# A change to a kernel

A Trainium2 kernel in Tile. Each change is traced through the code before it is run; then its result is given, and at the end why.

## The inputs

From the reference program:

~~~python
D_MODEL = 1024
BATCH = 1
SEQ = 256
DEPTH = 2
PL_DIM = 256
EPS = 1e-6
A_WIDTH = 512
A_GROUPS = 8
CONV_W = 3
SB_HEADS = 8
SB_HEAD_DIM = 64
SB_WIDTH = SB_HEADS * SB_HEAD_DIM
Q_BLOCK = 128
IN_EVEN = 3 * A_WIDTH + 3 * SB_WIDTH
MIX_EVEN = A_WIDTH + SB_WIDTH
C_WIDTH = 2048
C_GROUPS = 8
C_GROUP_DIM = C_WIDTH // C_GROUPS
CHUNK = 128
N_GROUPS = 4
EXP_PER_GROUP = 8
N_EXPERTS = N_GROUPS * EXP_PER_GROUP
TOP_K = 2
D_EXPERT = 256
N_EVEN = (DEPTH + 1) // 2
N_ODD = DEPTH // 2
kernel_name = "hybrid_conv_stickbreak_gmlp_hmoe"
_drawn_inputs = setup_inputs
def setup_inputs(seed: int = 0) -> dict:
    key = jax.random.key(seed)
    ks = jax.random.split(key, 24)
    D = D_MODEL
    return {
        "x": _nrm(ks[0], (BATCH, SEQ, D), 1.0),
        "p": _nrm(ks[1], (DEPTH, BATCH, SEQ, PL_DIM), 1.0),
        "norm_mix": _gain(ks[2], (DEPTH, D)),
        "norm_ffn": _gain(ks[3], (DEPTH, D)),
        "norm_pl": _gain(ks[4], (DEPTH, D)),
        "final_norm": _gain(ks[5], (D,)),
        "w_in_even": _nrm(ks[6], (N_EVEN, D, IN_EVEN), D ** -0.5),
        "conv_w_even": _nrm(ks[7], (N_EVEN, CONV_W, A_WIDTH), CONV_W ** -0.5),
        "w_out_even": _nrm(ks[8], (N_EVEN, MIX_EVEN, D), MIX_EVEN ** -0.5),
        "w_in_odd": _nrm(ks[9], (N_ODD, D, 2 * C_WIDTH), D ** -0.5),
        "g_v_odd": _gain(ks[10], (N_ODD, C_WIDTH)),
        "w_s_odd": _nrm(ks[11], (N_ODD, C_GROUPS, CHUNK, CHUNK), CHUNK ** -0.5),
        "b_s_odd": 1.0 + _nrm(ks[12], (N_ODD, C_GROUPS, CHUNK), 0.02),
        "w_out_odd": _nrm(ks[13], (N_ODD, C_WIDTH, D), C_WIDTH ** -0.5),
        "router_c": _nrm(ks[14], (DEPTH, D, N_GROUPS), D ** -0.5),
        "router_c_b": _nrm(ks[15], (DEPTH, N_GROUPS), 0.01),
        "router_f": _nrm(ks[16], (DEPTH, D, N_EXPERTS), D ** -0.5),
        "router_f_b": _nrm(ks[17], (DEPTH, N_EXPERTS), 0.01),
        "moe_w1": _nrm(ks[18], (DEPTH, N_EXPERTS, D, D_EXPERT), D ** -0.5),
        "moe_w3": _nrm(ks[19], (DEPTH, N_EXPERTS, D, D_EXPERT), D ** -0.5),
        "moe_w2": _nrm(ks[20], (DEPTH, N_EXPERTS, D_EXPERT, D), D_EXPERT ** -0.5),
        "w_pe": _nrm(ks[21], (DEPTH, PL_DIM, D), PL_DIM ** -0.5),
        "w_pg": _nrm(ks[22], (DEPTH, D, D), D ** -0.5),
    }
def setup_inputs(seed=0):
    import zlib
    import numpy as np
    out = dict(_drawn_inputs(seed))
    spreads = {}
    factors = {'norm_pl': 34.405,
     'final_norm': 7.271,
     'g_v_odd': 25.588,
     'b_s_odd': 17.959,
     'router_c_b': 24.66,
     'router_f_b': 3.669}
    for name, (base, spread) in spreads.items():
        noise = np.random.default_rng([zlib.crc32(name.encode()), seed]).standard_normal(out[name].shape)
        drawn = base * np.exp(spread * noise) if base else spread * noise
        out[name] = __import__('jax').numpy.asarray(drawn.astype(out[name].dtype))
    for name, factor in factors.items():
        out[name] = (out[name] * factor).astype(out[name].dtype)
    return out
~~~

## The kernel

This version passes the check below. Parts that the changes do not touch are left out, as marked.

~~~python
from contextlib import ExitStack
import concourse.bass as bass
import concourse.tile as tile
from concourse import mybir
from concourse.bass import ds
F32 = mybir.dt.float32
F32R = mybir.dt.float32r
BF16 = mybir.dt.bfloat16
I32 = mybir.dt.int32
AF = mybir.ActivationFunctionType
ALU = mybir.AluOpType
AX = mybir.AxisListType
P = 128
T = 256
D = 1024
KD = 8
EPS = 1e-6
NG = 4
EPG = 8
NE = 32
DE = 256
HEADS = 8
NEG = -1.0e30
BUFS = 20
SPARE = 4
HOLD = (8, 6, 8, 6)
UP_PIECES = 2
DOWN_PIECES = 2
MIX_PIECES = 1
AHEAD = 2
GROW_BUFS = 1
OVER_AT = 3
REST_AT = 3
WARM = 28
EVEN_ENG = "aadaad"
def body(tc, x, p, norm_mix, norm_ffn, norm_pl, final_norm,
         w_in_even, conv_w_even, w_out_even,
         w_in_odd, g_v_odd, w_s_odd, b_s_odd, w_out_odd,
         router_c, router_c_b, router_f, router_f_b,
         moe_w1, moe_w3, moe_w2, w_pe, w_pg, out, stop=None):
    nc = tc.nc
    ctx = ExitStack()
    ctx.enter_context(tc.manual_schedule())
    cp = ctx.enter_context(tc.tile_pool(name="cp", bufs=1))
    rawp = ctx.enter_context(tc.tile_pool(name="rawp", bufs=BUFS))
    ap_ = ctx.enter_context(tc.tile_pool(name="actp", bufs=2))
    sp_ = ctx.enter_context(tc.tile_pool(name="smallp", bufs=2))
    pp = ctx.enter_context(tc.tile_pool(name="pp", bufs=2, space=bass.MemoryType.PSUM))
    def f(a):
        return a.bitcast(F32)
    def psum(name, tag="mm", dt=F32):
        n = 1024 if tag == "y" else 512
        return pp.tile([P, n], dt, name=name, tag=tag)
    def big(name, shape, dt=F32):
        return rawp.tile(shape, dt, name=name, tag="raw")
    act_tag = {"att": "wa", "u": "wa", "sl": "wa", "ptok": "wa",
               "gt": "wb", "he": "wb",
               "hs": "wc", "yH": "wc", "gHL": "wc", "gTo": "wc",
               "rbc": "S", "rows": "ST", "grows": "ST", "jp": "S",
               "zc": "wd", "yL": "wd", "vsq": "wd", "Sov": "wd"}
    def act(name, shape, dt=F32):
        return ap_.tile(shape, dt, name=name, tag=act_tag.get(name, name),
                        bufs=1 if name == "junk" else 2)
    pairs = ("gts", "ss", "rstd", "msq")
    def small(name, shape, dt=F32):
        return sp_.tile(shape, dt, name=name, tag=name, bufs=2 if name in pairs else 1)
    loads, units = [], []
    pos = {"load": 0, "split": 0, "take": 0, "hold": HOLD[0]}
    raws = {}
    done = {}
    def add_unit(srcs, eng="a", pieces=None):
        loads.append(srcs)
        width = sum(src.shape[1] * src.shape[2] for src, _ in srcs)
        units.append((width, eng, pieces or max(MIX_PIECES, len(srcs))))
    def emit_loads():
        while (pos["load"] < len(loads)
               and len(raws) + 2 * len(done) + 1 + SPARE + pos["hold"] <= BUFS):
            i = pos["load"]
            raw = rawp.tile([P, 2048], F32, name="raw", tag="raw")
            for src, o in loads[i]:
                a, b = src.shape[1], src.shape[2]
                nc.sync.dma_start(raw[:, o:o + a * b].rearrange("p (a b) -> p a b", b=b), src)
            raws[i] = raw
            pos["load"] += 1
    def split_pieces(i, apart=False):
        width, eng, pieces = units[i]
        wh = rawp.tile([P, 2048], F32R, name="wh", tag="raw")
        wl = rawp.tile([P, 2048], F32R, name="wl", tag="raw")
        raw = raws.pop(i)
        done[i] = (wh, wl)
        def hi(j):
            c = slice(j * width // pieces, (j + 1) * width // pieces)
            if eng == "a":
                nc.scalar.copy(wh[:, c], raw[:, c])
            else:
                nc.vector.tensor_copy(wh[:, c], raw[:, c])
        def lo(j):
            c = slice(j * width // pieces, (j + 1) * width // pieces)
            nc.vector.tensor_tensor(wl[:, c], raw[:, c], f(wh[:, c]), op=ALU.subtract)
        def piece(j):
            hi(j)
            lo(j)
        if apart:
            return [(lambda j=j: hi(j), lambda j=j: lo(j)) for j in range(pieces)]
        return [lambda j=j: piece(j) for j in range(pieces)]
    def ahead(n=None, between=None):
        while pos["split"] < min(pos["take"] + (AHEAD if n is None else n), len(units)):
            for i, pc in enumerate(split_pieces(pos["split"])):
                pc()
                if i == 0 and between is not None:
                    between()
                    between = None
            pos["split"] += 1
            emit_loads()
        if between is not None:
            between()
    def take(b, defer=False, keep=False):
        i = pos["take"]
        ahead(1 if defer else AHEAD + 1)
        pos["take"] += 1
        if not keep:
            for j in [j for j in done if j < i]:
                done.pop(j)
            emit_loads()
        return [w[:, 0:units[i][0]].rearrange("p (a b) -> p a b", b=b) for w in done[i]]
    def col_chunk(w, c0, parts=1, **kw):
        v = w[:, c0:c0 + 256].rearrange("(k p) n -> p k n", p=P)
        n = KD // parts
        add_unit([(v[:, i * n:(i + 1) * n, :], i * n * 256) for i in range(parts)],
                 **kw)
    def row_chunks(w, c0, eng="aa"):
        v = w[:, c0:c0 + 512].rearrange("(k p) n -> p k n", p=P)
        for k0 in (0, 4):
            add_unit([(v[:, k0:k0 + 4, :], 0)], eng[k0 // 4])
    def out_chunk(w, kt, **kw):
        add_unit([(w.rearrange("(k p) n -> p k n", p=P)[:, kt:kt + 2, :], 0)], **kw)
    def pe_chunk(li, n):
        add_unit([(w_pe[li].rearrange("(p j) n -> p j n", j=2)[:, :, n * 512:(n + 1) * 512], 0)])
    def moe_units(li):
        for e in range(NE + 1):
            if e < NE:
                for k0 in (0, 4):
                    add_unit([(w[li, e].rearrange("(p k) n -> p k n", k=KD)[:, k0:k0 + 4, :], o)
                              for w, o in ((moe_w1, 0), (moe_w3, 1024))], pieces=UP_PIECES)
            if e == NE:
                pe_chunk(li, 1)
            if e > 0:
                add_unit([(moe_w2[li, e - 1].rearrange("(p j) n -> p j n", j=2), 0)],
                         pieces=DOWN_PIECES)
    wi, wo = w_in_even[0], w_out_even[0]
    col_chunk(wi, 1536, parts=2, eng="d")
    for c0 in (1792, 2048, 2304):
        col_chunk(wi, c0)
    row_chunks(wi, 2560)
    for i in range(2):
        for j, c0 in enumerate((0, 1024, 512)):
            col_chunk(wi, c0 + 256 * i, eng=EVEN_ENG[3 * i + j])
    EVEN_ORDER = [4, 0, 6, 2]
    for i, kt in enumerate(EVEN_ORDER):
        out_chunk(wo, kt)
    pe_chunk(0, 0)
    def layer_units(li):
        moe_units(li)
        for c0 in (0, 512):
            row_chunks(w_pg[li], c0, "da" if c0 == 0 else "aa")
    layer_units(0)
    for b in range(4):
        row_chunks(w_in_odd[0], 2048 + 512 * b)
    col_chunk(w_in_odd[0], 0)
    col_chunk(w_in_odd[0], 256)
    for i in range(8):
        out_chunk(w_out_odd[0], 2 * i)
        if i < 6:
            col_chunk(w_in_odd[0], 256 * (i + 2))
    pe_chunk(1, 0)
    layer_units(1)
    def mm3(ps, xs, ws, start, stop, between=None):
        n = len(xs)
        seq = ([(x[0], w[0]) for x, w in zip(xs, ws)] + [(x[1], w[0]) for x, w in zip(xs, ws)]
               + [(x[0], w[1]) for x, w in zip(xs, ws)])
        for i, (x, w) in enumerate(seq):
            nc.tensor.matmul(ps, x, w, start=start and i == 0, stop=stop and i == 3 * n - 1)
            if i == 2 * n - 1 and between is not None:
                between()
    h = cp.tile([P, 2, D], F32, name="h")
    def gain(row):
        g = cp.tile([P, D], F32, name="grow", tag="grow", bufs=GROW_BUFS)
        nc.gpsimd.dma_start(g, row.to_broadcast([P, D]))
        return g
    grows = act("grows", [8, P])
    rows = act("rows", [28, P])
    nc.sync.dma_start(h[:, 0], x[0, 0:P, :])
    nc.sync.dma_start(grows, norm_mix[0].rearrange("(j c) -> j c", c=P))
    nc.sync.dma_start(h[:, 1], x[0, P:T, :])
    emit_loads()
    ones_b = cp.tile([P, P], BF16, name="ones_b")
    nc.vector.memset(ones_b, 1.0)
    mhalf = cp.tile([P, 2], F32, name="mhalf")
    nc.vector.memset(mhalf, -0.5)
    jp = act("jp", [P, P])
    nc.gpsimd.iota(jp, pattern=[[1, P]], base=0, channel_multiplier=-1,
                   allow_small_or_imprecise_dtypes=True)
    ident = cp.tile([P, P], F32, name="ident")
    nc.vector.tensor_scalar(ident, jp, 0.0, None, op0=ALU.is_equal)
    ident_b = cp.tile([P, P], BF16, name="ident_b")
    nc.vector.tensor_copy(ident_b, ident)
    negmask = cp.tile([P, P], BF16, name="negmask")
    nc.vector.tensor_scalar(negmask, jp, 0.0, NEG, op0=ALU.is_le, op1=ALU.mult)
    negtri = cp.tile([P, P], F32R, name="negtri")
    nc.vector.tensor_scalar(negtri, jp, 0.0, -1.0, op0=ALU.is_le, op1=ALU.mult)
    negones = cp.tile([P, P], F32R, name="negones")
    nc.vector.tensor_scalar(negones, jp, 0.0, -1.0, op0=ALU.mult, op1=ALU.add)
    upper_b = cp.tile([P, P], BF16, name="upper_b")
    nc.vector.tensor_scalar(upper_b, jp, 0.0, None, op0=ALU.is_gt)
    causal = cp.tile([P, P], F32, name="causal")
    nc.vector.tensor_scalar(causal, jp, 0.0, None, op0=ALU.is_ge)
    slots = cp.tile([P, P], F32, name="slots")
    nc.gpsimd.iota(slots, pattern=[[1, P]], base=0, channel_multiplier=0,
                   allow_small_or_imprecise_dtypes=True)
    desc = cp.tile([P, 2, 8], F32, name="desc")
    nc.gpsimd.iota(desc, pattern=[[0, 2], [-1, 8]], base=8, channel_multiplier=0,
                   allow_small_or_imprecise_dtypes=True)
    gbase = cp.tile([P, 2, NG], F32, name="gbase")
    nc.gpsimd.iota(gbase, pattern=[[0, 2], [256, NG]], base=0, channel_multiplier=0,
                   allow_small_or_imprecise_dtypes=True)
    gbase_b = cp.tile([P, 2, NG], BF16, name="gbase_b")
    nc.vector.tensor_copy(gbase_b, gbase)
    nc.gpsimd.dma_start(rows[0:12, :], conv_w_even[0].rearrange("i (j c) -> (i j) c", c=P))
    nc.gpsimd.dma_start(rows[12:28, :], g_v_odd[0].rearrange("(j c) -> j c", c=P))
    gcols = cp.tile([P, 8], F32, name="gcols")
    cols = cp.tile([P, 28], F32, name="cols")
    conv_c, gv_c = 0, 12
    def make_cols(dst, src, n, warm=0):
        tpc = psum("tpc", "tp")
        for _ in range(warm):
            nc.tensor.matmul(tpc[:, 128:256], ones_b, ones_b, start=True, stop=True)
        nc.tensor.transpose(tpc[:, 0:n], src, ident[0:n, 0:n])
        nc.vector.tensor_copy(dst, tpc[:, 0:n])
    def router_operands(li):
        wr = cp.tile([P, KD, 36], F32, name=f"wr{li}", tag="wr")
        nc.gpsimd.dma_start(wr[:, :, 0:NG], router_c[li].rearrange("(k p) n -> p k n", p=P))
        nc.gpsimd.dma_start(wr[:, :, NG:36], router_f[li].rearrange("(k p) n -> p k n", p=P))
        br = cp.tile([P, 36], F32, name=f"br{li}", tag="br", bufs=2)
        nc.gpsimd.dma_start(br[:, 0:NG], router_c_b[li:li + 1, :].to_broadcast([P, NG]))
        nc.gpsimd.dma_start(br[:, NG:36], router_f_b[li:li + 1, :].to_broadcast([P, NE]))
        return wr, br
    class Norm:
        def __init__(self, g, gained=True):
            self.ss = small("ss", [P, 2, 2])
            self.g = g
            self.hg = big("hg", [P, 2, D]) if gained else None
            self.r = None
        def gained(self, tt, n):
            c = slice(n * 512, (n + 1) * 512)
            nc.vector.tensor_tensor(self.hg[:, tt, c], h[:, tt, c], self.g[:, c], op=ALU.mult)
        def square(self, tt, n):
            c = slice(n * 512, (n + 1) * 512)
            junk = act("junk", [P, 512], BF16)
            nc.scalar.activation(junk, h[:, tt, c], AF.Square, scale=1.0 / 32.0,
                                 accum_out=self.ss[:, tt, n:n + 1])
        def quarter(self, tt, n):
            self.gained(tt, n)
            self.square(tt, n)
        def rstd(self, tts=(0, 1)):
            if self.r is None:
                self.r = small("rstd", [P, 2])
            s = slice(tts[0], tts[-1] + 1)
            rstd_of(self.r[:, s], self.ss[:, s, 0], self.ss[:, s, 1])
            return self.r
        def rows(self):
            ps = psum("rb", "tp")
            for tt in range(2):
                nc.tensor.transpose(ps[:, tt * P:(tt + 1) * P],
                                    self.r[:, tt:tt + 1].to_broadcast([P, P]), ident)
            rb = act("rbc", [P, T])
            nc.vector.tensor_copy(rb, ps[:, 0:T])
            return rb
    def rstd_of(r, a, b):
        e = small("msq", [P, 2])[:, 0:a.shape[1]]
        nc.vector.scalar_tensor_tensor(e, a, EPS, b, op0=ALU.add, op1=ALU.add)
        nc.gpsimd.tensor_tensor(r, e, mhalf[:, 0:a.shape[1]], op=ALU.pow)
    def turn(norm, tt, n, hi, lo):
        tp = psum("tp", "tp")
        for j in range(4):
            k = 4 * n + j
            nc.tensor.transpose(tp[:, j * P:(j + 1) * P], norm.hg[:, tt, k * P:(k + 1) * P], ident)
        tv = tp.rearrange("p (k t) -> p k t", t=P)
        dh = hi[:, 4 * n:4 * n + 4, tt * P:(tt + 1) * P]
        nc.scalar.copy(dh, tv)
        nc.vector.tensor_tensor(lo[:, 4 * n:4 * n + 4, tt * P:(tt + 1) * P], tv, f(dh),
                                op=ALU.subtract)
# ... lines 292 to 309 left out
    def proj_rows(xH, xL, tag="mm", hook=None):
        pss = [psum("pr", tag)[:, 0:512] for _ in range(2)]
        for i in range(2):
            ahead()
            wh, wl = take(512, True)
            for tt in range(2):
                rows_part(pss[tt], xH, xL, wh, wl, i, tt, slice(0, 512),
                          hook if i == 0 and tt == 1 else None)
        return pss
    def rows_part(ps, xH, xL, wh, wl, i, tt, c, between=None):
        s = slice(tt * P, (tt + 1) * P)
        mm3(ps, [(xH[:, 4 * i + k, s], xL[:, 4 * i + k, s]) for k in range(4)],
            [(wh[:, k, c], wl[:, k, c]) for k in range(4)], i == 0, i == 1, between)
    def out_acc(ps, ys, first, last, after=None, more=0):
        ahead(1 if last else AHEAD + 1 + more)
        wh, wl = take(D, True)
        for n in range(2):
            c = slice(n * 512, (n + 1) * 512)
            for tt in range(2):
                s = slice(tt * P, (tt + 1) * P)
                mm3(ps[tt][:, c], [(yH[:, s], yL[:, s]) for yH, yL in ys],
                    [(wh[:, j, c], wl[:, j, c]) for j in range(2)], first, last)
                if after is not None:
                    after(tt, n)
    def add_h(ps, tt, n):
        c = slice(n * 512, (n + 1) * 512)
        nc.vector.tensor_tensor(h[:, tt, c], h[:, tt, c], ps, op=ALU.add)
    def turn_plain(norm, tt, n, hT):
        tp = psum("tp", "tp")
        for j in range(4):
            k = 4 * n + j
            nc.tensor.transpose(tp[:, j * P:(j + 1) * P], norm.hg[:, tt, k * P:(k + 1) * P], ident)
        nc.scalar.copy(hT[:, 4 * n:4 * n + 4, tt * P:(tt + 1) * P],
                       tp.rearrange("p (k t) -> p k t", t=P))
# ... lines 344 to 346 left out
        def logits(tt, n):
            for k in range(4 * n, 4 * n + 4):
                nc.tensor.matmul(lps[:, tt * 64:tt * 64 + 36], hT[:, k, tt * P:(tt + 1) * P],
                                 wr[:, k, :], start=(tt == 0 and k == 0), stop=True,
                                 skip_group_check=True)
        def after(tt, n):
            add_h(ops[tt][:, n * 512:(n + 1) * 512], tt, n)
            nxt.gained(tt, n)
            if n == 0 or tt == 0:
                nxt.square(tt, n)
            if (tt, n) == (0, 1):
                turn_plain(nxt, 0, 0, hT)
                turn_plain(nxt, 1, 0, hT)
# ... lines 360 to 373 left out
    def bt(a):
        return a.unsqueeze(1).to_broadcast([P, 2, T])
    def even_mixer(norm, late_loads):
# ... lines 377 to 388 left out
        def view(a):
            return a.rearrange("p (a t) -> p a t", t=P)
# ... lines 391 to 432 left out
        def att_z(hp):
            z = pp.tile([P, 2, 512], F32, name="z", tag="y")
# ... lines 435 to 446 left out
        def att_soft(hps):
            for hp in hps:
                sps[hp] = act("att", [P, 2, 384])
                nc.scalar.activation(sps[hp], zs[hp][:, :, 0:384], AF.Abs)
            ahead(3)
# ... lines 452 to 455 left out
            for hp in hps:
                nc.vector.scalar_tensor_tensor(sps[hp], zs[hp][:, :, 0:384], 0.0, sps[hp],
                                               op0=ALU.max, op1=ALU.add)
                x = rawp.tile([P, 2048], F32R, name="spx", tag="raw")
# ... lines 460 to 463 left out
        def att_sum(hp):
            z = zs[hp]
            for i in range(2):
                for x in xs[hp]:
                    nc.tensor.matmul(z[:, i, 0:384], negtri, x[:, i], start=False, stop=True,
                                     skip_group_check=True)
                for x in xs[hp]:
                    nc.tensor.matmul(z[:, i, 128:256], negones, x[:, i, 256:384], start=False,
                                     stop=True, skip_group_check=True)
            nc.scalar.activation(sps[hp], z[:, :, 0:384], AF.Exp)
# ... lines 474 to 502 left out
        def conv_out(bps, acc, i):
            nc.vector.tensor_tensor(acc, bps, acc, op=ALU.mult)
            nc.scalar.copy(yH[:, 2 * i:2 * i + 2, :], acc)
            nc.vector.tensor_tensor(yL[:, 2 * i:2 * i + 2, :], acc, f(yH[:, 2 * i:2 * i + 2, :]),
                                    op=ALU.subtract)
# ... lines 508 to 532 left out
        return nxt, lps, piece1, pT
    def odd_mixer(norm, xH, xL, w_sT, b_bc, make_w_sT, g_next, ptok, wr, hook):
        rb = None
        v = [big("v0", [P, 4, 512]), big("v1", [P, 4, 512])]
        ssp = small("ssp", [P, 2, 4])
        for b in range(4):
# ... lines 539 to 543 left out
            if b == 2:
                make_w_sT()
                pT = turn_p(ptok)
            for tt in range(2):
                nc.scalar.activation(v[tt][:, b, :], pss[tt], AF.Gelu_apprx_tanh,
# ... lines 549 to 553 left out
        def proj_u():
            ups = proj_cols(xH, xL)
            u = act("u", [P, 2, T])
            nc.vector.tensor_tensor(u, ups, bt(rb), op=ALU.mult)
            nc.scalar.activation(u, u, AF.Gelu_apprx_tanh)
            return u
# ... lines 560 to 604 left out
    def turn_p(ptok):
        pH = cp.tile([P, 2, T], F32R, name="pH", tag="pH")
        pL = cp.tile([P, 2, T], F32R, name="pL", tag="pL")
        for tt in range(2):
            tp = psum("tp", "tp")
            for k in range(2):
                nc.tensor.transpose(tp[:, k * P:(k + 1) * P], ptok[:, tt, k::2], ident)
            tv = tp[:, 0:256].rearrange("p (k t) -> p k t", t=P)
            dh = pH[:, :, tt * P:(tt + 1) * P]
            nc.scalar.copy(dh, tv)
            nc.vector.tensor_tensor(pL[:, :, tt * P:(tt + 1) * P], tv, f(dh), op=ALU.subtract)
        return pH, pL
    def embed(pT, wpe, pe, n, tt):
        pH, pL = pT
        wh, wl = wpe
        s = slice(tt * P, (tt + 1) * P)
        ps = psum("peps", "tp")
        mm3(ps, [(pH[:, j, s], pL[:, j, s]) for j in range(2)],
            [(wh[:, j, :], wl[:, j, :]) for j in range(2)], True, True)
        nc.scalar.copy(pe[:, tt, n * 512:(n + 1) * 512], ps)
    def moe(li, norm, lps, piece1, br, pT, g_next):
# ... lines 626 to 629 left out
        def bc(a, n):
            return a.unsqueeze(2).to_broadcast([P, 2, n])
        def first_max(vals, n, tagp):
            m = small(tagp + "m", [P, 2])
            nc.vector.tensor_reduce(m, vals, axis=AX.X, op=ALU.max)
            eq = small(tagp + "e", [P, 2, n])
            nc.vector.tensor_tensor(eq, vals, bc(m, n), op=ALU.is_equal)
            nc.vector.tensor_tensor(eq, eq, desc[:, :, 0:n], op=ALU.mult)
            fm = small(tagp + "f", [P, 2])
            nc.vector.tensor_reduce(fm, eq, axis=AX.X, op=ALU.max)
            oh = small(tagp + "o", [P, 2, n])
            nc.vector.tensor_tensor(oh, eq, bc(fm, n), op=ALU.is_equal)
            return m, oh
# ... lines 643 to 675 left out
        G = small("G", [P, 2, NG])
# ... lines 677 to 686 left out
        def select(S, gi, tt, eng=nc.vector):
            eng.tensor_scalar(S, slots, keys[:, tt, gi:gi + 1] if gi else key[:, tt:tt + 1],
                                    None, op0=ALU.is_equal)
# ... lines 690 to 692 left out
        def xg_row(k, hl):
            return xg[(2 * k + hl) // 5][:, (2 * k + hl) % 5]
        def gather(S, b, tag="tp"):
            gat = psum("gat", tag)
            for k in range(4):
                for tt in range(2):
                    nc.tensor.matmul(gat[:, k * P:(k + 1) * P], hg[:, tt, 4 * b + k::KD],
                                     f(S)[:, tt], start=(tt == 0), stop=(tt == 1))
            return gat[:, 0:512].rearrange("p (k t) -> p k t", t=P)
        def keep(gat, b):
            ks = slice(4 * b, 4 * b + 4)
            nc.scalar.copy(xg0[:, 0, ks, :], gat)
            nc.vector.tensor_tensor(xg0[:, 1, ks, :], gat, f(xg0[:, 0, ks, :]), op=ALU.subtract)
# ... lines 706 to 732 left out
        comb = cp.tile([P, 2, NG, EPG + 1], F32, name="comb", tag="comb")
        nc.vector.tensor_copy(comb[:, :, :, EPG], bc(r, NG))
        nc.vector.tensor_tensor(comb[:, :, :, 0:EPG],
                                lsel.unsqueeze(2).to_broadcast([P, 2, NG, EPG]),
                                G.unsqueeze(3).to_broadcast([P, 2, NG, EPG]), op=ALU.mult)
        keys = small("keys", [P, 2, NG])
        nc.vector.tensor_tensor(keys, bc(key, NG), gbase, op=ALU.subtract)
        rk = small("rk", [P, NG])
        nc.vector.tensor_copy(rk, rps[:, 8:12])
        def up(e, half):
            gi = e // EPG
            if half == 0:
                hps[e] = psum("hps", "mm")
            wh, wl = [w.rearrange("p (w k) n -> p w k n", w=2) for w in take(DE, True)]
            ks = range(4 * half, 4 * half + 4)
            if gi == 0:
                xs = [(xg0[:, 0, k, :], xg0[:, 1, k, :]) for k in ks]
            else:
                c = slice((gi - 1) * P, gi * P)
                xs = [(xg_row(k, 0)[:, c], xg_row(k, 1)[:, c]) for k in ks]
            mm3(hps[e].rearrange("p (w n) -> p w n", w=2), xs,
                [(wh[:, :, k, :], wl[:, :, k, :]) for k in range(4)], half == 0, half == 1)
        hs = []
        def split_hg(tt):
            if tt == 0:
                hs.extend([big("hgH", [P, 2, D], F32R), big("hgL", [P, 2, D], F32R)])
            nc.scalar.copy(hs[0][:, tt], hg[:, tt])
            nc.vector.tensor_tensor(hs[1][:, tt], hg[:, tt], f(hs[0][:, tt]), op=ALU.subtract)
        def select_rest():
            xg.extend([big("xg", [P, 5, 384], F32R) for _ in range(3)])
            last = big("xgS", [P, 3, 384], F32R)
            xg.append(last)
            S3.append(last[:, 1:3])
            for tt in range(2):
                for gi in range(1, NG):
                    select(S3[0][:, tt, (gi - 1) * P:gi * P], gi, tt, nc.gpsimd)
        def gather_rest(k):
            for hl in range(2):
                ps = psum("gat", "tp")[:, 0:384]
                for tt in range(2):
                    nc.tensor.matmul(ps, hs[hl][:, tt, k::KD], S3[0][:, tt], start=(tt == 0),
                                     stop=(tt == 1))
                nc.scalar.copy(xg_row(k, hl), ps)
        def group_rows(gi):
            state[gi] = slot_rows(S3[0][:, :, (gi - 1) * P:gi * P], gi, "gts")
        kov = small("kov", [P, 2])
        cmi = small("cmi", [P, 1], I32)
        def beyond():
            cmax = small("cmax", [P, 1])
            nc.vector.tensor_reduce(cmax, rk, axis=AX.X, op=ALU.max)
            nc.vector.tensor_copy(cmi, cmax)
            nc.vector.tensor_tensor(rsel, gbase, G, op=ALU.mult)
            nc.vector.tensor_reduce(kov, rsel, axis=AX.X, op=ALU.add)
            nc.vector.scalar_tensor_tensor(kov, key, -128.0, kov, op0=ALU.add, op1=ALU.subtract)
        def slot_rows(S, gi, name):
            ps = psum("sl", "tp")
            m = EPG + 1 if gi is not None else NG * (EPG + 1)
            for tt in range(2):
                c = comb[:, tt, gi, :] if gi is not None else comb[:, tt].rearrange("p g e -> p (g e)")
                nc.tensor.matmul(ps[:, 0:m], f(S)[:, tt], c, start=(tt == 0), stop=(tt == 1))
            for tt in range(2):
                nc.tensor.transpose(ps[:, 128 + tt * P:128 + (tt + 1) * P], f(S)[:, tt], ident)
            if gi is not None:
                gt = small(name, [P, EPG + 1])
                nc.vector.tensor_copy(gt, ps[:, 0:m])
            else:
                gt = small(name, [P, NE + 1])
                nc.vector.tensor_copy(gt[:, 0:NE].rearrange("p (g e) -> p g e", e=EPG),
                                      ps[:, 0:m].rearrange("p (g e) -> p g e", g=NG)[:, :, 0:EPG])
                nc.vector.tensor_copy(gt[:, NE:NE + 1], ps[:, EPG:EPG + 1])
            st = act("ST", [P, T], F32R)
            nc.scalar.copy(st, ps[:, 128:128 + T])
            return gt, st
        def scatter(st, oH, oL, tt, n):
            s = slice(tt * P, (tt + 1) * P)
            c = slice(n * 512, (n + 1) * 512)
            ps = psum("sc", "tp")
            nc.tensor.matmul(ps, st[:, s], oH[:, c], start=True, stop=False)
            nc.tensor.matmul(ps, st[:, s], oL[:, c], start=False, stop=True)
            add_h(ps, tt, n)
        def hidden(e, split=True):
            gts = state[e // EPG][0]
            sl = act("sl", [P, DE])
            nc.scalar.activation(sl, hps[e][:, 0:DE], AF.Silu, scale=gts[:, EPG:EPG + 1])
            he = act("he", [P, DE])
            nc.vector.scalar_tensor_tensor(he, sl, gts[:, e % EPG:e % EPG + 1],
                                           hps[e][:, DE:2 * DE], op0=ALU.mult, op1=ALU.mult)
            if split:
                ahead()
            return he
        def turn_hidden(he):
            tp = psum("htp", "tp")
            for j in range(2):
                nc.tensor.transpose(tp[:, j * P:(j + 1) * P], he[:, j::2], ident)
            gs = act("gHL", [P, 4, P], F32R)
            tv = tp[:, 0:256].rearrange("p (j t) -> p j t", t=P)
            nc.scalar.copy(gs[:, 0:2], tv)
            nc.vector.tensor_tensor(gs[:, 2:4], tv, f(gs[:, 0:2]), op=ALU.subtract)
            return gs[:, 0:2], gs[:, 2:4]
        def down(e, gH, gL, after=None, keep=False):
            gi = e // EPG
            if e % EPG == 0:
                ys[gi] = psum("yps", "y")
            wh, wl = take(D, True, keep)
            for n in range(2):
                c = slice(n * 512, (n + 1) * 512)
                mm3(ys[gi][:, c], [(gH[:, j, :], gL[:, j, :]) for j in range(2)],
                    [(wh[:, j, c], wl[:, j, c]) for j in range(2)],
                    e % EPG == 0, e % EPG == EPG - 1)
                if after is not None:
                    after(n)
        def group_out(gi, n, o):
            c = slice(n * 512, (n + 1) * 512)
            nc.scalar.copy(o[:, 0, c], ys[gi][:, c])
            nc.vector.tensor_tensor(o[:, 1, c], ys[gi][:, c], f(o[:, 0, c]), op=ALU.subtract)
        extra = []
        def pop():
            if extra:
                extra.pop(0)()
        def queue_out(gi, o):
            st = state[gi][1]
            for n in range(2):
                for tt in range(2):
                    extra.append(lambda tt=tt, n=n: scatter(st, o[:, 0], o[:, 1], tt, n))
        def overflow():
            cnt = nc.values_load(cmi[0:1, 0:1], min_val=0, max_val=T)
            with tc.If(cnt > P):
                S = act("Sov", [P, 2, P], F32R)
                for tt in range(2):
                    nc.vector.tensor_scalar(S[:, tt], slots, kov[:, tt:tt + 1], None,
                                            op0=ALU.is_equal)
                ovf = big("ovf", [P, 2, D])
                xg = ovf[:, 0].rearrange("p (k t) -> p k t", t=P)
                for b in range(2):
                    nc.scalar.copy(xg[:, 4 * b:4 * b + 4, :], gather(S, b))
                gts, st = slot_rows(S, None, "gtso")
                with tc.For_i(0, NE, 1) as ei:
                    def whole(w, k):
                        t = rawp.tile([P, 2048], F32, name="wo", tag="raw")
                        t = t.rearrange("p (a b) -> p a b", a=k)
                        nc.sync.dma_start(t, w[li, ds(ei, 1)].rearrange(
                            "o (p k) n -> p (o k) n", k=k))
                        return t
                    hp = psum("hps", "mm")
                    for i, w in enumerate((moe_w1, moe_w3)):
                        wt = whole(w, KD)
                        for k in range(KD):
                            nc.tensor.matmul(hp[:, i * DE:(i + 1) * DE], xg[:, k, :],
                                             wt[:, k, :], start=(k == 0), stop=(k == KD - 1))
                    w2 = whole(moe_w2, 2)
                    sl = act("sl", [P, DE])
                    nc.scalar.activation(sl, hp[:, 0:DE], AF.Silu, scale=gts[:, NE:NE + 1])
                    he = act("he", [P, DE])
                    nc.vector.scalar_tensor_tensor(he, sl, gts[:, ds(ei, 1)], hp[:, DE:2 * DE],
                                                   op0=ALU.mult, op1=ALU.mult)
                    tp = psum("htp", "tp")
                    for j in range(2):
                        nc.tensor.transpose(tp[:, j * P:(j + 1) * P], he[:, j::2], ident)
                    gT = act("gTo", [P, 2, P])
                    nc.vector.tensor_copy(gT, tp[:, 0:256].rearrange("p (j t) -> p j t", t=P))
                    for n in range(2):
                        c = slice(n * 512, (n + 1) * 512)
                        yp = psum("yop", "tp")
                        for j in range(2):
                            nc.tensor.matmul(yp, gT[:, j, :], w2[:, j, c], start=(j == 0),
                                             stop=(j == 1))
                        nc.scalar.copy(ovf[:, 1, c], yp)
                    for tt in range(2):
                        for n in range(2):
                            c = slice(n * 512, (n + 1) * 512)
                            ps = psum("sc", "tp")
                            nc.tensor.matmul(ps, f(st)[:, tt * P:(tt + 1) * P], ovf[:, 1, c],
                                             start=True, stop=True)
                            add_h(ps, tt, n)
        up(0, 0)
        ahead()
        up(0, 1)
        ahead()
        state[0] = slot_rows(S0, 0, "gts")
        he = {0: hidden(0, False)}
        up(1, 0)
        gHL = turn_hidden(he.pop(0))
        ahead()
        up(1, 1)
        ahead()
        down(0, *gHL)
        he[1] = hidden(1)
        beyond()
        for e in range(2, NE):
            if e == REST_AT:
                select_rest()
                extra.extend([lambda: split_hg(0), lambda: split_hg(1)])
                extra.extend([lambda k=k: gather_rest(k) for k in range(KD)])
            if e % EPG == EPG - 2 and e // EPG < NG - 1:
                extra.append(lambda gi=e // EPG + 1: group_rows(gi))
            if e == EPG:
                pos["hold"] = HOLD[3]
            if e == OVER_AT - 1:
                pos["hold"] = max(HOLD[1], 8)
            if e == OVER_AT:
                overflow()
                pos["hold"] = HOLD[1]
                emit_loads()
            up(e, 0)
            ahead()
            gHL = turn_hidden(he.pop(e - 1))
            up(e, 1)
            ahead(AHEAD if e < NE - 1 else 3)
            pop()
            down(e - 1, *gHL)
            he[e] = hidden(e, e < NE - 1)
            if e % EPG == 0:
                o = big("o", [P, 2, D], F32R)
                for n in range(2):
                    group_out(e // EPG - 1, n, o)
                queue_out(e // EPG - 1, o)
            else:
                pop()
        assert not extra
        pos["hold"] = HOLD[2]
        wpe = take(512, True)
        (hi, lo), = split_pieces(pos["split"], apart=True)
        pos["split"] += 1
        hi()
        gHL = turn_hidden(he.pop(NE - 1))
        lo()
        emit_loads()
        oF = big("oF", [P, D])
        ahead(3)
        embed(pT, wpe, pe, 1, 0)
        def after(n):
            c = slice(n * 512, (n + 1) * 512)
            nc.scalar.copy(oF[:, c], ys[NG - 1][:, c])
            if n == 0:
                embed(pT, wpe, pe, 1, 1)
        down(NE - 1, *gHL, after=after, keep=True)
        nxt = Norm(g_next())
        st = f(state[NG - 1][1])
        sums = {}
        for n in range(2):
            c = slice(n * 512, (n + 1) * 512)
            for tt in range(2):
                sums[tt, n] = psum("scl", ("mm", "y")[n])[:, 0:512]
                nc.tensor.matmul(sums[tt, n], st[:, tt * P:(tt + 1) * P], oF[:, c], start=True,
                                 stop=True)
        xH = big("xTH", [P, KD, T], F32R)
        xL = big("xTL", [P, KD, T], F32R)
        for n in range(2):
            for tt in range(2):
                add_h(sums[tt, n], tt, n)
                nxt.quarter(tt, n)
            if n == 0:
                for tt in range(2):
                    turn(nxt, tt, 0, xH, xL)
        nxt.rstd()
        return pe, nxt, xH, xL
    def per_layer(norm, pe, xH, xL, g_next, turn_next=None):
        r = norm.r
        nxt = Norm(g_next())
        def hook0():
            for t in range(2):
                turn(norm, t, 1, xH, xL)
        def hook1():
            if turn_next is not None:
                for t in range(2):
                    turn_next(nxt, t, 0)
        def sigmoid(ps, tt, m=512):
            gt = act("gt", [P, 512])[:, 0:m]
            nc.scalar.activation(gt, ps, AF.Sigmoid, scale=r[:, tt:tt + 1])
            return gt
        def gated(gt, tt, c):
            nc.vector.tensor_tensor(gt, gt, pe[:, tt, c], op=ALU.mult)
            nc.vector.tensor_tensor(h[:, tt, c], h[:, tt, c], gt, op=ALU.add)
        def quarters(pss, n, piece=None):
            gts = [sigmoid(pss[0], 0)]
            if piece is not None:
                piece[0]()
            gts.append(sigmoid(pss[1], 1))
            for tt in range(2):
                gated(gts[tt], tt, slice(n * 512, (n + 1) * 512))
                nxt.quarter(tt, n)
            if piece is not None:
                piece[1]()
        pss = proj_rows(xH, xL, "mm", hook=hook0)
        nc.scalar.activation(small("warm", [P, 1]), mhalf[:, 0:1], AF.Sigmoid)
        if turn_next is not None:
            quarters(pss, 0)
            pss = proj_rows(xH, xL, "y", hook=hook1)
            (piece,) = split_pieces(pos["split"], apart=True)
            pos["split"] += 1
            quarters(pss, 1, piece)
            return nxt
        ahead()
        quarters(pss, 0)
        ws = [take(512, True), take(512, True, keep=True)]
        sq = small("ss3", [P, 3])
        rr = small("rfin", [P, 2])
        cs = [(0, 0, 512), (1, 0, 256), (1, 256, 512)]
        pss = []
        for j, (tt, c0, c1) in enumerate(cs):
            pss.append(psum("pr", ("y", "y", "mm")[j])[:, 0:c1 - c0])
            for i in range(2):
                rows_part(pss[j], xH, xL, *ws[i], i, tt, slice(c0, c1))
        gts = [sigmoid(pss[0], 0), sigmoid(pss[1], 1, 256)]
        def scale(tt, c, act):
            c = slice(*c)
            if act:
                nc.scalar.activation(nxt.hg[:, tt, c], nxt.hg[:, tt, c], AF.Copy,
                                     scale=rr[:, tt:tt + 1])
            else:
                nc.vector.tensor_scalar(nxt.hg[:, tt, c], nxt.hg[:, tt, c], rr[:, tt:tt + 1], None,
                                        op0=ALU.mult)
        def send(tt):
            nc.sync.dma_start(out[0, tt * P:(tt + 1) * P, :], nxt.hg[:, tt])
        for j, (tt, c0, c1) in enumerate(cs):
            o = slice(512 + c0, 512 + c1)
            gated(gts[j], tt, o)
            if j == 2:
                scale(0, (0, D), True)
                send(0)
            junk = act("junk", [P, 512], BF16)
            nc.scalar.activation(junk[:, 0:c1 - c0], h[:, tt, o], AF.Square, scale=1.0 / 32.0,
                                 accum_out=sq[:, j:j + 1])
            nc.vector.tensor_tensor(nxt.hg[:, tt, o], h[:, tt, o], nxt.g[:, o], op=ALU.mult)
            if j == 1:
                gts.append(sigmoid(pss[2], 1, 256))
                rstd_of(rr[:, 0:1], nxt.ss[:, 0, 0:1], sq[:, 0:1])
                nc.vector.tensor_tensor(sq[:, 1:2], sq[:, 1:2], nxt.ss[:, 1, 0:1], op=ALU.add)
        rstd_of(rr[:, 1:2], sq[:, 1:2], sq[:, 2:3])
        scale(1, (0, 384), True)
        scale(1, (384, D), False)
        send(1)
        return None
    def load_p(li):
        t = act("ptok", [P, 2, 256])
        nc.gpsimd.dma_start(t, p[li, 0].rearrange("(a t) d -> t a d", t=P))
        return t
    late = {}
    def late_loads():
        late["p"] = load_p(0)
        late["r"] = router_operands(0)
        late["g"] = gain(norm_ffn[0:1, :])
    norm, lps, piece1, pT = even_mixer(Norm(None, False), late_loads)
    pe, norm, pxH, pxL = moe(0, norm, lps, piece1, late["r"][1], pT, lambda: gain(norm_pl[0:1, :]))
    xT = {}
    def turn_next(nxt, tt, n):
        if not xT:
            xT["h"] = big("xTH1", [P, KD, T], F32R)
            xT["l"] = big("xTL1", [P, KD, T], F32R)
        turn(nxt, tt, n, xT["h"], xT["l"])
    norm = per_layer(norm, pe, pxH, pxL, lambda: gain(norm_mix[1:2, :]), turn_next)
    wsb = big("wsb", [P, 2, 8, P])
    w_sT, b_bc = wsb[:, 0], wsb[:, 1]
    w_raw = big("w_raw", [P, 8, P])
    nc.gpsimd.dma_start(w_raw, w_s_odd[0].rearrange("g t s -> t g s"))
    nc.gpsimd.dma_start(b_bc.rearrange("p g t -> p (g t)"),
                        b_s_odd.rearrange("o g t -> o (g t)").to_broadcast([P, 1024]))
    wr, br = router_operands(1)
    p1 = load_p(1)
    def make_w_sT():
        for g0 in (0, 4):
            tp = psum("wtp", "tp")
            for k in range(4):
                nc.tensor.transpose(tp[:, k * P:(k + 1) * P], w_raw[:, g0 + k, :], ident)
            nc.vector.tensor_tensor(w_sT[:, g0:g0 + 4, :], tp.rearrange("p (k t) -> p k t", t=P),
                                    causal.unsqueeze(1).to_broadcast([P, 4, P]), op=ALU.mult)
    def hook():
        for t in range(2):
            turn_next(norm, t, 1)
    norm, lps, piece1, pT = odd_mixer(norm, xT["h"], xT["l"], w_sT, b_bc, make_w_sT,
                              gain(norm_ffn[1:2, :]), p1, wr, hook)
    pe, norm, pxH, pxL = moe(1, norm, lps, piece1, br, pT, lambda: gain(norm_pl[1:2, :]))
    per_layer(norm, pe, pxH, pxL, lambda: gain(final_norm.unsqueeze(0)))
    ctx.close()
_INS = ['x', 'p', 'norm_mix', 'norm_ffn', 'norm_pl', 'final_norm', 'w_in_even', 'conv_w_even',
        'w_out_even', 'w_in_odd', 'g_v_odd', 'w_s_odd', 'b_s_odd', 'w_out_odd', 'router_c',
        'router_c_b', 'router_f', 'router_f_b', 'moe_w1', 'moe_w3', 'moe_w2', 'w_pe', 'w_pg']
def kernel(**inputs):
    import numpy as np
    import concourse.bacc as bacc
    from concourse.bass_utils import run_bass_kernel_spmd
    nc = bacc.Bacc("TRN2", target_bir_lowering=False, num_devices=1)
    arrays, args = {}, []
    for name in _INS:
        a = np.ascontiguousarray(inputs[name])
        arrays[f"in_{name}_dram"] = a
        args.append(nc.dram_tensor(f"in_{name}_dram", a.shape, mybir.dt.from_np(a.dtype),
                                   kind="ExternalInput").ap())
    args.append(nc.dram_tensor("out_0_dram", (1, T, D), F32, kind="ExternalOutput").ap())
    with tile.TileContext(nc) as tc:
        body(tc, *args)
    r = run_bass_kernel_spmd(nc, [arrays], core_ids=[0])
    return r.results[0]["out_0_dram"]
~~~

## The check

Each version is built for the chip and then run in the instruction-level simulator with its race detector on. The run must end, and the outputs must be finite and agree with the reference within bounds. A version can fail by a data race, a semaphore race, a deadlock, NaN or inf, wrong values, a read of memory that it has not written, or a refusal by the build. The simulator fills memory that was never written with NaN and refuses most reads of bytes that still belong to an earlier tile. Tile gives a tile its slot at its first write; tiles of one tag take their slots in the order in which the code first writes them, while other ready work may be reordered; a deadlock over slots is found when the kernel is built.

## Change 1, to the kernel above

~~~diff
--- before.py
+++ after.py
@@ -53,7 +53,7 @@
         return pp.tile([P, n], dt, name=name, tag=tag)
     def big(name, shape, dt=F32):
         return rawp.tile(shape, dt, name=name, tag="raw")
-    act_tag = {"att": "wa", "u": "wa", "sl": "wa", "ptok": "wa",
+    act_tag = {"att": "wb", "u": "wb", "sl": "wb", "ptok": "wb",
                "gt": "wb", "he": "wb",
                "hs": "wc", "yH": "wc", "gHL": "wc", "gTo": "wc",
                "rbc": "S", "rows": "ST", "grows": "ST", "jp": "S",
~~~

### Trace

1. The diff has one hunk. In `act_tag`, the names `att`, `u`, `sl`, `ptok` move from tag `wa` to tag `wb`, which already holds `gt` and `he`. `act` gives `bufs=2`, so six names share two slots of pool `actp`, and tag `wa` disappears. No shape, index, semaphore or PSUM tile changes.

2. Space. `att` is [P,2,384] F32, 3072 bytes. `u`, `ptok` and `gt` are 2048 bytes, and `sl` and `he` are 1024 bytes. Before, `wa` took 2 x 3072 and `wb` took 2 x 2048. Now `wb` takes 2 x 3072, so SBUF use falls by 4096 bytes per partition. Space closes.

3. Even mixer. `att` and `ptok` already shared one pair of slots. The printed lines of this phase first write no `gt` or `he`. Their relative order within the tag is unchanged, and the printed lines bring no new rival. Parts of `att_soft`, `att_z` and `finish_mixer` are left out, so nothing more is claimed there.

4. MoE start. Does `sl` beside `he` fit in two slots on the ordinary path? `hidden(0, False)` writes `sl0` (slot A), then `he0` (slot B) in the `scalar_tensor_tensor` that reads `sl0`. `sl0` is then finished. `gHL = turn_hidden(he.pop(0))` reads `he0` through two transposes, before `he[1] = hidden(1)`. So `sl1` takes a free slot and `he1` the other. In trip e=2, `turn_hidden(he.pop(1))` precedes `hidden(2)`, so `sl2` and `he2` fit as well. The same holds at e=16 and at e=31, after which `turn_hidden(he.pop(NE - 1))` reads the last one. At most one `sl` and one `he` are alive, which is exactly two.

5. Trip e=3 has another user of the tag. `OVER_AT = 3`, and `if e == OVER_AT: overflow()` stands before `up(e, 0)` and before `gHL = turn_hidden(he.pop(e - 1))`. At that point `he[2]` has been written by `hidden(2)`, and its reader, the transpose of `he[:, j::2]`, comes after the overflow code. So `he[2]` holds one `wb` slot throughout the block.

6. Inside `with tc.If(cnt > P)` and `with tc.For_i(0, NE, 1) as ei`, the code makes `sl = act("sl", [P, DE])` and writes it with the Silu activation. That takes the second `wb` slot. Next comes `he = act("he", [P, DE])`, first written by `nc.vector.scalar_tensor_tensor(he, sl, ...)`. This instruction reads `sl`, so `sl` cannot be released before it runs, and it needs a slot for `he`. The holders are `he[2]` and `sl`, so there is no third slot. In the version before the change, `sl` took a `wa` slot and the inner `he` took the `wb` slot beside `he[2]`, so two per tag sufficed.

7. Could `he[2]` be read early, ahead of the conditional? Its reader `turn_hidden` first writes a PSUM tile `htp` of tag `tp`. The block writes several `tp` tiles earlier in code order: `gat`, `sl` rows, and its own `htp`, `yop` and `sc`. Tiles of one tag are first written in code order, so the later `htp` cannot be written before the block's own tiles. The block's own `htp` needs the inner `he`, so the wait closes into a cycle: inner `he` waits for the slot of `he[2]`, whose release waits for transposes that come after inner `he`.

8. Does the branch's being untaken at run time matter? Slots are assigned when the kernel is built, and the body of the `If` is traced whatever `cnt` is. The cycle exists regardless of the inputs.

9. Remaining users. In `per_layer`, `gts` holds two `gt` tiles at once. The printed part has the third one made after `gated(gts[0], ...)`, and no `sl`, `he` or `u` is alive there. `p1 = load_p(1)` is issued after the first `per_layer`, when its `gt` tiles have had their last reads. In `odd_mixer`, `ptok` is used by `turn_p` at b=2, and `u` comes from `proj_u`. Those users shared a tag before as well, and `gate` is left out. No further certain fault is seen there.

10. Weighing. The slot cycle in `overflow()` of layer 0 is independent of data and timing, and it is met while slots are being assigned, before any simulation. No value, race or space fault precedes it. The forecast is that the build finds a deadlock over the two `wb` slots, held by `he[2]` and the inner `sl` while the inner `he` waits.

Verdict before the run: it deadlocks (chance of passing: 3 in 100).

### Result

The version deadlocked.

~~~text
DeadlockException: Deadlock detected!
Tile sl_1664 (needed by I-1594, BassTileConditionalBlock from kernel.py::859) is waiting for a slot of tag 'wb' of pool 'actp' (bufs=2); only 1 of that tag's slots is held (by he_1562), but this control-flow block can't start until as many are free as its body uses.
If the tiles on a line above must be live at the same time, raise bufs= for their tag or give some of them another tag.
  line 1122, in kernel: with tile.TileContext(nc) as tc:
~~~

## Trying a fix

Steps 5 to 7 found it: he_1562 is `he[2]`. At the block's entry (I-1594), with wb's bufs=2, one slot is free for sl_1664, but the body needs two. Three slots are needed, which keeps the six names together.

~~~diff
--- before.py
+++ after.py
@@ -61,5 +61,5 @@
     def act(name, shape, dt=F32):
         return ap_.tile(shape, dt, name=name, tag=act_tag.get(name, name),
-                        bufs=1 if name == "junk" else 2)
+                        bufs={"junk": 1, "wb": 3}.get(act_tag.get(name, name), 2))
     pairs = ("gts", "ss", "rstd", "msq")
     def small(name, shape, dt=F32):
~~~

With `he[2]` in one of three slots, the conditional block finds two free for its `sl` and `he`. All names of `wb` get the same count, and `junk` keeps 1. The tag takes 3 x 3072 = 9216 bytes per partition, below the 10240 of the two former tags, so space should hold. The printed users elsewhere need at most two. The left-out mixer lines could hold more, but that is unlikely. Chance of passing: 93 in 100.

The patched version passed the check.

The run confirms that with three `wb` slots the build orders the block and that outputs, space and races pass; the patched version was not run on a chip. It cures the fault. The tag takes 9216 bytes, so 1024 of the 4096 bytes per partition that the change saved remain. The forecast's "unlikely" about the left-out mixer lines was a guess. The pass shows that three slots are enough for those lines, not that they need at most two.

## Why change 1 failed

The deciding rule is in the message: a control-flow block "can't start until as many are free as its body uses". It comes from the build's assignment of slots, so a tile still held from before the block counts against all that the body uses together.

Before the change, the body's two names lay in different tags. It used one slot of `wa` and one of `wb`, and the second `wb` slot was free beside `he[2]`.

On a chip. The build stops while the instructions are being ordered, so no program exists and nothing reaches a chip.

The trace in hindsight. The forecast of a deadlock was right. Steps 5 and 8 decide it with the first half of step 6 and the first half of step 7, on the order of the `tp` tiles: `he[2]` is alive across the block, and the body of the block needs two slots of `wb`.

Steps 6, 7 and 10 get the waiting party wrong. Step 6 says "The holders are `he[2]` and `sl`", step 7 "inner `he` waits for the slot of `he[2]`", and step 10 "held by `he[2]` and the inner `sl`". By the message only one slot is held, and the whole block waits at its entry; the inner `sl` never got a slot.

The byte counts of step 2 recount correctly: 10240 before, 6144 after.

To carry over. When names are merged into one tag of a Tile pool, count how many of its `bufs` slots each `If` or loop body uses in all, not only at one time, add the tiles of that tag written before the block and not used in it whose last use lies after it and cannot be ordered before it, and compare the sum with `bufs`.
